# Start-up of the kernel: order of the first-norm row pipeline on ScalarE and VectorE, and the first index projection on TensorE

A Trainium2 kernel in raw Bass, reviewed for correctness before it was run.

## The reference

~~~python
import jax, jax.numpy as jnp
from jax import lax
import numpy as np
D_MODEL = 1024
BATCH = 1
SEQ = 1024
DEPTH = 1
DEC_BATCH = 1
DEC_SEQ = 32
PAST_LEN = 128
CHUNK = 64
HEAD_DIM = 64
D_CONV = D_MODEL // 2
CONV_W = 3
SWA_HEADS = 8
SWA_KV = 2
WINDOW = 128
DSA_HEADS = 8
DSA_KV = 2
TOPK_MAX = 256
IDX_HEADS = 4
IDX_DIM = 64
QBLK = 128
D_FF = 2816
FFN_CONV_W = 3
EPS = 1e-6
NEG = -1e30
SCALE = HEAD_DIM ** -0.5
IDX_SCALE = IDX_DIM ** -0.5
SPLIT_SIZES = [D_CONV, D_CONV, D_CONV,
               SWA_HEADS * HEAD_DIM, SWA_KV * HEAD_DIM, SWA_KV * HEAD_DIM,
               DSA_HEADS * HEAD_DIM, DSA_KV * HEAD_DIM, DSA_KV * HEAD_DIM,
               IDX_HEADS * IDX_DIM, IDX_DIM, IDX_HEADS,
               D_MODEL, D_MODEL, D_MODEL]
SPLIT_POINTS = [int(v) for v in np.cumsum(SPLIT_SIZES)[:-1]]
P_IN = int(sum(SPLIT_SIZES))
kernel_name = 'hybrid_streaming_encoder_step'
def rmsnorm(x, g):
    x32 = x.astype(jnp.float32)
    y = x32 * lax.rsqrt(jnp.mean(x32 * x32, axis=-1, keepdims=True) + EPS)
    return y.astype(x.dtype) * g
def causal_dwconv(u, buf, w):
    T = u.shape[1]
    full = jnp.concatenate([buf.astype(u.dtype), u], axis=1)
    y = full[:, 0:T] * w[0]
    for j in range(1, w.shape[0]):
        y = y + full[:, j:j + T] * w[j]
    return y, full[:, T:]
def sink_softmax(s, sink):
    m = jnp.maximum(jnp.max(s, axis=-1, keepdims=True), sink)
    e = jnp.exp(s - m)
    return e / (jnp.sum(e, axis=-1, keepdims=True) + jnp.exp(sink - m))
def swa_prompt(q, k, v, sinks):
    b, T = q.shape[:2]
    nc = T // CHUNK
    nw = WINDOW // CHUNK
    G = SWA_HEADS // SWA_KV
    pad = ((0, 0), (WINDOW, 0), (0, 0), (0, 0))
    kp = jnp.pad(k, pad).reshape(b, nc + nw, CHUNK, SWA_KV, HEAD_DIM)
    vp = jnp.pad(v, pad).reshape(b, nc + nw, CHUNK, SWA_KV, HEAD_DIM)
    kw = jnp.concatenate([kp[:, j:j + nc] for j in range(nw + 1)], axis=2)
    vw = jnp.concatenate([vp[:, j:j + nc] for j in range(nw + 1)], axis=2)
    slot_off = jnp.arange((nw + 1) * CHUNK) // CHUNK - nw
    valid = (jnp.arange(nc)[:, None] + slot_off[None, :]) >= 0
    qc = q.reshape(b, nc, CHUNK, SWA_KV, G, HEAD_DIM)
    s = jnp.einsum('bcqkgd,bcskd->bckgqs', qc, kw).astype(jnp.float32) * SCALE
    s = jnp.where(valid[None, :, None, None, None, :], s, NEG)
    p = sink_softmax(s, sinks.astype(jnp.float32).reshape(1, 1, SWA_KV, G, 1, 1))
    o = jnp.einsum('bckgqs,bcskd->bcqkgd', p.astype(v.dtype), vw)
    return o.reshape(b, T, SWA_HEADS * HEAD_DIM), k[:, T - WINDOW:], v[:, T - WINDOW:]
def swa_step(q, k, v, k_buf, v_buf, sinks):
    b, T = q.shape[:2]
    G = SWA_HEADS // SWA_KV
    kall = jnp.concatenate([k_buf.astype(k.dtype), k], axis=1)
    vall = jnp.concatenate([v_buf.astype(v.dtype), v], axis=1)
    qg = q.reshape(b, T, SWA_KV, G, HEAD_DIM)
    s = jnp.einsum('bqkgd,bskd->bkgqs', qg, kall).astype(jnp.float32) * SCALE
    p = sink_softmax(s, sinks.astype(jnp.float32).reshape(1, SWA_KV, G, 1, 1))
    o = jnp.einsum('bkgqs,bskd->bqkgd', p.astype(v.dtype), vall)
    n = k_buf.shape[1]
    return o.reshape(b, T, SWA_HEADS * HEAD_DIM), kall[:, -n:], vall[:, -n:]
def select_keys(qi, ki, wi, ok, topk):
    logits = jax.nn.relu(jnp.einsum('bqhd,bsd->bqhs', qi, ki).astype(jnp.float32) * IDX_SCALE)
    score = jnp.einsum('bqhs,bqh->bqs', logits, wi.astype(jnp.float32) * (IDX_HEADS ** -0.5))
    if ok is None:
        _, idx = lax.top_k(score, topk)
        valid = jnp.ones(idx.shape, dtype=bool)
    else:
        okb = jnp.broadcast_to(ok, score.shape)
        _, idx = lax.top_k(jnp.where(okb, score, NEG), topk)
        valid = jnp.take_along_axis(okb, idx, axis=-1)
    return idx, valid
def sparse_attend(q, k, v, idx, valid):
    b, Q = q.shape[:2]
    G = DSA_HEADS // DSA_KV
    kg = jax.vmap(lambda kk, ii: kk[ii])(k, idx)
    vg = jax.vmap(lambda vv, ii: vv[ii])(v, idx)
    qg = q.reshape(b, Q, DSA_KV, G, HEAD_DIM)
    s = jnp.einsum('bqkgd,bqskd->bqkgs', qg, kg).astype(jnp.float32) * SCALE
    s = jnp.where(valid[:, :, None, None, :], s, NEG)
    p = jax.nn.softmax(s, axis=-1)
    o = jnp.einsum('bqkgs,bqskd->bqkgd', p.astype(v.dtype), vg)
    return o.reshape(b, Q, DSA_HEADS * HEAD_DIM)
def dsa_prompt(q, k, v, qi, ki, wi):
    b, T = q.shape[:2]
    nblk = T // QBLK
    topk = min(TOPK_MAX, T // 4)
    key_chunk = jnp.arange(T) // CHUNK
    def to_blocks(a):
        return jnp.moveaxis(a.reshape((b, nblk, QBLK) + a.shape[2:]), 1, 0)
    def block(args):
        qb, qib, wib, bi = args
        t = bi * QBLK + jnp.arange(QBLK)
        ok = key_chunk[None, :] <= (t // CHUNK)[:, None]
        idx, valid = select_keys(qib, ki, wib, ok, topk)
        return sparse_attend(qb, k, v, idx, valid)
    o = lax.map(block, (to_blocks(q), to_blocks(qi), to_blocks(wi), jnp.arange(nblk)))
    return jnp.moveaxis(o, 0, 1).reshape(b, T, DSA_HEADS * HEAD_DIM)
def dsa_step(q, k, v, qi, ki, wi, k_past, v_past, ki_past):
    kall = jnp.concatenate([k_past.astype(k.dtype), k], axis=1)
    vall = jnp.concatenate([v_past.astype(v.dtype), v], axis=1)
    kiall = jnp.concatenate([ki_past.astype(ki.dtype), ki], axis=1)
    topk = min(TOPK_MAX, kall.shape[1] // 4)
    idx, valid = select_keys(qi, kiall, wi, None, topk)
    return sparse_attend(q, kall, vall, idx, valid)
def layer(x, is_prompt, conv_a_buf, swa_k_buf, swa_v_buf, dsa_k_past, dsa_v_past, idx_k_past, ffn_buf,
          norm_mix, w_in, conv_a, w_a_out, attn_sinks, w_swa_o, w_dsa_o, w_out,
          norm_ffn, w_gate, w_up, conv_ffn, w_down):
    b, T, _ = x.shape
    h = rmsnorm(x, norm_mix)
    (a_b, a_c, a_x, qb, kb, vb, qc, kc, vc, qi, ki, wi, g_a, g_b, g_c) = jnp.split(h @ w_in, SPLIT_POINTS, axis=-1)
    y_conv, new_conv_a = causal_dwconv(a_c * a_x, conv_a_buf, conv_a)
    br_a = (a_b * y_conv) @ w_a_out
    qb = qb.reshape(b, T, SWA_HEADS, HEAD_DIM)
    kb = kb.reshape(b, T, SWA_KV, HEAD_DIM)
    vb = vb.reshape(b, T, SWA_KV, HEAD_DIM)
    if is_prompt:
        o_b, new_swa_k, new_swa_v = swa_prompt(qb, kb, vb, attn_sinks)
    else:
        o_b, new_swa_k, new_swa_v = swa_step(qb, kb, vb, swa_k_buf, swa_v_buf, attn_sinks)
    br_b = o_b @ w_swa_o
    qc = qc.reshape(b, T, DSA_HEADS, HEAD_DIM)
    kc = kc.reshape(b, T, DSA_KV, HEAD_DIM)
    vc = vc.reshape(b, T, DSA_KV, HEAD_DIM)
    qi = qi.reshape(b, T, IDX_HEADS, IDX_DIM)
    if is_prompt:
        o_c = dsa_prompt(qc, kc, vc, qi, ki, wi)
    else:
        o_c = dsa_step(qc, kc, vc, qi, ki, wi, dsa_k_past, dsa_v_past, idx_k_past)
    br_c = o_c @ w_dsa_o
    merged = jax.nn.sigmoid(g_a) * br_a + jax.nn.sigmoid(g_b) * br_b + jax.nn.sigmoid(g_c) * br_c
    x = x + merged @ w_out
    h2 = rmsnorm(x, norm_ffn)
    g_conv, new_ffn = causal_dwconv(h2 @ w_gate, ffn_buf, conv_ffn)
    x = x + (jax.nn.silu(g_conv) * (h2 @ w_up)) @ w_down
    return x, new_conv_a, new_swa_k, new_swa_v, kc, vc, ki, new_ffn
def setup_inputs(seed: int = 0) -> dict:
    key = jax.random.key(seed)
    ks = jax.random.split(key, 24)
    def nrm(k, shape, scale):
        return jax.random.normal(k, shape, jnp.float32) * scale
    swa_cache = min(WINDOW, PAST_LEN)
    return {
        'x_prompt': nrm(ks[0], (BATCH, SEQ, D_MODEL), 1.0),
        'x_sample': nrm(ks[1], (DEC_BATCH, DEC_SEQ, D_MODEL), 1.0),
        'state_conv_a': nrm(ks[2], (DEPTH, DEC_BATCH, CONV_W - 1, D_CONV), 0.5),
        'cache_swa_k': nrm(ks[3], (DEPTH, DEC_BATCH, swa_cache, SWA_KV, HEAD_DIM), 1.0),
        'cache_swa_v': nrm(ks[4], (DEPTH, DEC_BATCH, swa_cache, SWA_KV, HEAD_DIM), 1.0),
        'cache_dsa_k': nrm(ks[5], (DEPTH, DEC_BATCH, PAST_LEN, DSA_KV, HEAD_DIM), 1.0),
        'cache_dsa_v': nrm(ks[6], (DEPTH, DEC_BATCH, PAST_LEN, DSA_KV, HEAD_DIM), 1.0),
        'cache_idx_k': nrm(ks[7], (DEPTH, DEC_BATCH, PAST_LEN, IDX_DIM), 1.0),
        'state_ffn_conv': nrm(ks[8], (DEPTH, DEC_BATCH, FFN_CONV_W - 1, D_FF), 1.0),
        'norm_mix': 1.0 + nrm(ks[9], (DEPTH, D_MODEL), 0.1),
        'w_in': nrm(ks[10], (DEPTH, D_MODEL, P_IN), D_MODEL ** -0.5),
        'conv_a': nrm(ks[11], (DEPTH, CONV_W, D_CONV), 0.5),
        'w_a_out': nrm(ks[12], (DEPTH, D_CONV, D_MODEL), D_CONV ** -0.5),
        'attn_sinks': nrm(ks[13], (DEPTH, SWA_HEADS), 0.5),
        'w_swa_o': nrm(ks[14], (DEPTH, SWA_HEADS * HEAD_DIM, D_MODEL), (SWA_HEADS * HEAD_DIM) ** -0.5),
        'w_dsa_o': nrm(ks[15], (DEPTH, DSA_HEADS * HEAD_DIM, D_MODEL), (DSA_HEADS * HEAD_DIM) ** -0.5),
        'w_out': nrm(ks[16], (DEPTH, D_MODEL, D_MODEL), D_MODEL ** -0.5),
        'norm_ffn': 1.0 + nrm(ks[17], (DEPTH, D_MODEL), 0.1),
        'w_gate': nrm(ks[18], (DEPTH, D_MODEL, D_FF), D_MODEL ** -0.5),
        'w_up': nrm(ks[19], (DEPTH, D_MODEL, D_FF), D_MODEL ** -0.5),
        'conv_ffn': nrm(ks[20], (DEPTH, FFN_CONV_W, D_FF), 0.5),
        'w_down': nrm(ks[21], (DEPTH, D_FF, D_MODEL), D_FF ** -0.5),
        'norm_final': 1.0 + nrm(ks[22], (D_MODEL,), 0.1),
    }
def reference(x_prompt, x_sample, state_conv_a, cache_swa_k, cache_swa_v, cache_dsa_k, cache_dsa_v,
              cache_idx_k, state_ffn_conv, norm_mix, w_in, conv_a, w_a_out, attn_sinks, w_swa_o,
              w_dsa_o, w_out, norm_ffn, w_gate, w_up, conv_ffn, w_down, norm_final):
    xp, xs = x_prompt, x_sample
    p_ca, p_sk, p_sv, p_dk, p_dv, p_ik, p_fc = [], [], [], [], [], [], []
    s_ca, s_sk, s_sv, s_dk, s_dv, s_ik, s_fc = [], [], [], [], [], [], []
    for i in range(DEPTH):
        lw = (norm_mix[i], w_in[i], conv_a[i], w_a_out[i], attn_sinks[i], w_swa_o[i], w_dsa_o[i],
              w_out[i], norm_ffn[i], w_gate[i], w_up[i], conv_ffn[i], w_down[i])
        zb_a = jnp.zeros((xp.shape[0], CONV_W - 1, D_CONV), xp.dtype)
        zb_f = jnp.zeros((xp.shape[0], FFN_CONV_W - 1, D_FF), xp.dtype)
        xp, ca, sk, sv, dk, dv, ik, fc = layer(xp, True, zb_a, None, None, None, None, None, zb_f, *lw)
        p_ca.append(ca); p_sk.append(sk); p_sv.append(sv); p_dk.append(dk)
        p_dv.append(dv); p_ik.append(ik); p_fc.append(fc)
        xs, ca, sk, sv, dk, dv, ik, fc = layer(xs, False, state_conv_a[i], cache_swa_k[i], cache_swa_v[i],
                                               cache_dsa_k[i], cache_dsa_v[i], cache_idx_k[i],
                                               state_ffn_conv[i], *lw)
        s_ca.append(ca); s_sk.append(sk); s_sv.append(sv); s_dk.append(dk)
        s_dv.append(dv); s_ik.append(ik); s_fc.append(fc)
    y_prompt = rmsnorm(xp, norm_final)
    y_sample = rmsnorm(xs, norm_final)
    return (y_prompt, y_sample,
            jnp.stack(p_ca), jnp.stack(p_sk), jnp.stack(p_sv), jnp.stack(p_dk), jnp.stack(p_dv),
            jnp.stack(p_ik), jnp.stack(p_fc),
            jnp.stack(s_ca), jnp.stack(s_sk), jnp.stack(s_sv), jnp.stack(s_dk), jnp.stack(s_dv),
            jnp.stack(s_ik), jnp.stack(s_fc))
_drawn_inputs = setup_inputs
def setup_inputs(seed=0):
    import zlib
    import numpy as np
    out = dict(_drawn_inputs(seed))
    spreads = {}
    factors = {'attn_sinks': 45.146}
    for name, (base, spread) in spreads.items():
        noise = np.random.default_rng([zlib.crc32(name.encode()), seed]).standard_normal(out[name].shape)
        drawn = base * np.exp(spread * noise) if base else spread * noise
        out[name] = __import__('jax').numpy.asarray(drawn.astype(out[name].dtype))
    for name, factor in factors.items():
        out[name] = (out[name] * factor).astype(out[name].dtype)
    return out
~~~

## The kernel before

This version passed the check below.

Parts that the change does not touch are left out, as marked.

~~~python
from contextlib import ExitStack, contextmanager
import concourse.bass as bass
from concourse import mybir
ALU = mybir.AluOpType
ACT = mybir.ActivationFunctionType
F32 = mybir.dt.float32
F32R = mybir.dt.float32r
BF16 = mybir.dt.bfloat16
P = 128
D = 1024
KT = D // P
SEQ, DEC = 1024, 32
TOK = SEQ + DEC
BANK = 512
NB = 3
PIECE = TOK // NB
NT = SEQ // P
D_CONV = 512
CT = D_CONV // P
HD = 64
NH, NKV = 8, 2
NJ = NH // NKV
PAST = 128
CHUNK = 64
TOPK, TOPK_S = 256, (PAST + DEC) // 4
IDXH = 4
D_FF = 2816
FT = D_FF // P
DOWN_GROUPS = (5, 6, 5, 6)
EPS = 1e-6
NEG = -1e30
TAKEN = -3.0e38
SCALE = HD ** -0.5
C_AB, C_AC, C_AX = 0, 512, 1024
C_QB, C_KB, C_VB = 1536, 2048, 2176
C_QC, C_KC, C_VC = 2304, 2816, 2944
C_QI, C_KI, C_WI = 3072, 3328, 3392
C_G = 3396
J_IDX = 0
J_A = J_IDX + 4
J_GA = J_A + 3 * CT
J_B = J_GA + KT + 2
J_WG = J_B + NJ + 2
J_GB = J_WG + KT - 2
J_C = J_GB + 2 * KT
J_SG = J_C + NJ + 2
J_BC = J_SG + NB * KT
J_WO = J_BC + KT
J_FFN = J_WO + KT
J_DOWN = {0: J_FFN + 2, 2: J_FFN + 2 + KT}
J_END = J_DOWN[2] + KT
Q_A11, Q_A12, Q_S2, Q_S1, Q_S3, Q_S4, Q_A22 = range(7)
NQ = 7
KH = KT // 2
HALF = TOK // 2
QP = HALF // 2
HALVED = (1, 3)
PAIRS = KT // 2
KD = 3
DOWN_ORDER = (Q_A11, Q_S1, Q_S2, Q_S4, Q_S3, Q_A12, Q_A22)
LATE_ROWS, EARLY_ROWS = range(HALF // P + 1, SEQ // P + 1), range(HALF // P + 1)
V_NORM, V_CA, V_CF = 0, KT, KT + 3 * CT
V_NF = V_CF + 3 * FT
VEC_ROWS = V_NF + KT
S_CA, S_CF = 0, 2 * CT
S_ROWS = S_CF + 2 * FT
N_CA, N_CF = 0, 4 * CT
N_COLS = N_CF + 4 * FT
SEL = [i for i in range(NT) if (i + 1) * P > TOPK]
SEL_AT = {}
# ... lines 71 to 74 left out
SEL_COLS = _at
assert sorted(SEL_AT) == SEL
PACKED = SEL_AT[2]
TILES = (0, 1, 3, 4, 5, 6, 7, 2)
LAST_ROUNDS = {3: (1, 1, 1, 1), 4: (1, 1, 1, 1), 5: (2, 2, 2, 2), 6: (2, 2, 2, 2), 7: (3, 3, 2, 0)}
assert sum(map(sum, LAST_ROUNDS.values())) == TOPK // 8
ROUNDS = ((0, 240), (240, 720), (720, TOK))
SPARSE_ORDER = (0, 1, 4, 5, 6, 7, 3, 2)
MM_US = 0.461e-3
FIRST_SLOTS = {(-1, 0): KT, (-1, 1): 3}
# ... lines 85 to 116 left out
SPARSE_SLOTS = sparse_slots()
def rows_of(i):
    return P if i < NT else DEC
LATE_GATES = list(range(2, KT))
UNITS = KT // 2
STEPS_W = 1 + NT * NKV * 2
EARLY_UNITS = (UNITS, UNITS - 1)
# ... lines 124 to 153 left out
def build(nc, ins, outs):
    with ExitStack() as ctx:
        def sem(name):
            return ctx.enter_context(nc.semaphore(name))
        base = (nc.sbuf_base + 63) // 64 * 64
        UNIT = 4 * TOK
        def place(name, shape, dt, units, extra=0):
            return nc.alloc_sbuf_tensor_at(name, shape, dt, offset=base + int(units * UNIT) + extra)
        H_HI = place("h_hi", [P, KT, TOK], F32R, 0)
        X2 = place("residual", [P, KT, TOK], F32, 0)
        H_LO = place("h_lo", [P, KT, TOK], F32R, 8)
        G_HI = place("h2_hi", [P, KT, TOK], F32R, 8)
        MACC = place("merge_sum", [P, KT, TOK], F32, 16)
        M_HI = place("merged_hi", [P, KT, TOK], F32R, 16)
        HN = place("h_rows", [P, 3, D], F32, 16)
        NG = place("norm_mix_rows", [P, D], F32, 16, 3 * 4 * D)
        XJ = place("x_squares", [P, D], F32, 16, 4 * 4 * D)
        XIN = place("x_rows", [P, NT + 1, D], F32, 24)
        Y = place("y", [P, NT + 1, D], F32, 24)
        XR = place("x_rows_again", [P, NT + 1, D], F32, 24)
        A_HI = place("a_hi", [P, CT, TOK], F32R, 24)
        A_LO = place("a_lo", [P, CT, TOK], F32R, 28)
        QI = place("idx_q_parts", [P, IDXH, TOK], F32R, 16)
        KI = place("idx_k", [P, TOK], F32, 20)
        KI_HI = place("idx_k_hi", [P, TOK], F32R, 21)
        KI_LO = place("idx_k_lo", [P, TOK], F32R, 22)
        WIT = place("idx_w", [IDXH, TOK], F32, 23)
        Q_HI = place("q_hi", [P, NJ, TOK], F32R, 24)
        K_LO0 = place("k_lo0", [P, SEQ], F32R, 29)
        K_HI0 = place("k_hi0", [P, SEQ], F32R, 28)
        Q_LO = place("q_lo", [P, NJ, TOK], F32R, 30)
        O_HI = place("attn_hi", [P, NJ, TOK], F32R, 24)
        O_LO = place("attn_lo", [P, NJ, TOK], F32R, 30)
        O_SUM = place("attn_sum", [P, NJ, TOK], F32, 30)
        G_LO = place("h2_lo", [P, KT, TOK], F32R, 24)
        MASK = place("key_mask", [P, SEL_COLS], F32, 34)
        MASK16 = place("key_mask_16", [P, SEL_COLS], BF16, 34)
        MASK_T = place("key_mask_copy", [P, D], BF16, 38, 14336)
        GATE0 = place("gates_round0", [P, KT, ROUNDS[0][1]], F32, 34, 2 * PACKED)
        assert 2 * PACKED + 4 * KT * ROUNDS[0][1] <= 4 * PACKED
        GATES = place("gates_in_h", [P, 2 * KT, TOK], F32, 0)
        S_SB = place("idx_scores", [P, 2, D], F32, 38, 4608)
        KI_ROWS = place("idx_k_rows", [P, NT + 1, HD], F32, 38, 4608 + 8192)
        M_LO = place("merged_lo", [P, KT, TOK], F32R, 34)
        D_AT = {2: (16, 18), 1: (20, 32), 3: (34, 36), 4: (38, 40)}
        D_RAW = {d: place(f"mix{d}", [P, KH, HALF], F32, low) for d, (_, low) in D_AT.items()}
        D_HI = {d: place(f"mix{d}_hi", [P, KH, HALF], F32R, high) for d, (high, _) in D_AT.items()}
        D_LO = {d: place(f"mix{d}_lo", [P, KH, HALF], F32R, low) for d, (_, low) in D_AT.items()}
        F_AT = (16, 18, 20, 32, 34)
        F_HI = [place(f"ffn_hi{at}", [P, TOK], F32R, at) for at in F_AT]
        F_LO = [place(f"ffn_lo{at}", [P, TOK], F32R, at + 1) for at in F_AT]
        F_RAW = [place(f"ffn{at}", [P, TOK], F32, at + 1) for at in F_AT]
# ... lines 206 to 208 left out
        SPOTS = [int(at * UNIT) + h * UNIT // 2 for at in (14, 15, *range(24, 32), *range(38, 42)) for h in range(2)]
        SPOTS += [42 * UNIT + 3 * 4256, 42 * UNIT + 3 * 4256 + UNIT // 2]
        E_HI, E_LO, E_RAW = {}, {}, {}
# ... lines 212 to 216 left out
        SSQ = place("square_sums", [P, TOK], F32, 16)
        SQ = place("squares", [P, TOK], F32, 17)
        SQ_LAST = place("squares_last", [P, TOK], F32, 33)
        SQ_LATE = place("squares_last_late", [P, HALF], F32, 32)
        XG_A = place("y_columns", [P, KH, TOK], F32, 18)
        XG_B = place("y_columns_late", [P, KH, TOK], F32, 34)
        STATES = place("state_rows_out", [P, P], F32, 22, 3 * 4 * KH * P)
        F_OUT = nc.dram_tensor("ffn_tiles", (FT, P, TOK), F32, kind="Internal").ap()
        V_IN = place("vector_rows", [P, P], F32, 34)
        S_IN = place("state_rows", [P, P], F32, 34, 512)
        T0 = place("t0", [P, TOK + 4], F32, 42)
        T1 = place("t1", [P, TOK + 4], F32, 42, 4256)
        U = place("conv_in", [P, TOK + 4], F32, 42, 2 * 4256)
        T3 = place("t3", [P, TOK + 4], F32, 42, 3 * 4256)
        QS2 = place("sample_idx_q", [P, 2, P], F32, 42, 8704 + 1664)
        WS = place("sample_idx_w", [IDXH, P], F32, 42, 8704 + 2688)
        KSI = place("sample_idx_keys", [P, PAST + DEC], F32, 42, 8704)
        KCI = place("cache_idx_k_rows", [P, P], F32, 42, 8704 + 640)
        V_PARTS = place("v_parts", [P, NT, NKV * P], F32R, 38)
        PT_HI = place("probs_t_hi", [P, 2, BANK], F32R, 38, 8192)
        PT_LO = place("probs_t_lo", [P, 2, BANK], F32R, 38, 8192 + 4096)
        PT_S = place("probs_t_sample", [P, 2, BANK], F32, 38, 8192)
        K_T = place("k_columns", [P, TOK], F32, 38)
        V_T = place("v_columns", [P, TOK], F32, 38, 8192)
        PR = place("probs", [P, 4 * D], F32, 38, 16384)
        LATE = place("late_gates", [P, 2, NB, PIECE], F32, 38, 16384 + 2112)
        K_ROWS = place("k_rows", [P, NT + 1, P], F32, 38, 16384 + 2112)
        V_ROWS = place("v_rows", [P, NT + 1, P], F32, 38, 16384 + 2112 + 4608)
        KC = place("cache_k_rows", [P, P], F32, 38, 16384 + 2112 + 9216)
        KS = place("sample_k", [P, PAST + DEC], F32, 38, 32768)
        QS = place("sample_q", [P, P], F32, 38, 32768 + 640)
        wbase = 42 * UNIT + 4 * 4256
        RAW = place("w_raw", [P, 2, KT, P], F32, 0, wbase)
        WHI = place("w_hi", [P, 2, KT, P], F32R, 0, wbase + 8192)
        WLO = place("w_lo", [P, 2, KT, P], F32R, 0, wbase + 16384)
        WIN = place("w_raw_in_lo", [P, 2, KT, P], F32, 0, wbase + 16384)
        K_HI1 = place("k_hi1", [P, SEQ], F32R, 0, wbase)
        K_LO1 = place("k_lo1", [P, SEQ], F32R, 0, wbase + 4096)
        K_HI, K_LO = (K_HI0, K_HI1), (K_LO0, K_LO1)
# ... lines 256 to 259 left out
        QB = 4 * KH * P
        Q_HI_AT = [wbase + 8192 + QB * q for q in range(4)] + [spare(1, 3), spare(0, 0), spare(0, 1)]
        Q_LO_AT = [wbase + 16384 + QB * q for q in range(4)] + [22 * UNIT + 3 * QB, spare(1, 0), spare(1, 1)]
        WQ_HI = [quarter(f"quarter_hi{q}", F32R, at) for q, at in enumerate(Q_HI_AT)]
        WQ_LO = [quarter(f"quarter_lo{q}", F32R, at) for q, at in enumerate(Q_LO_AT)]
# ... lines 265 to 269 left out
        DB = 4 * KD * P
        DQ_HI, DQ_LO = {}, {}
# ... lines 272 to 277 left out
        DSUM = {Q_S1: quarter("down_sum1", F32, 42 * UNIT + DB * 6, KD * P),
# ... lines 279 to 289 left out
        IDENT = keep("ident", P)
        ONES = keep("ones", 1)
        VEC = keep("vectors", VEC_ROWS + S_ROWS)
        NEW = keep("new_states", N_COLS)
        MASK0 = keep("mask_causal", 2 * P)
        MASKW = keep("mask_window", 2 * P)
        MASK_S = keep("mask_sample", PAST + DEC)
        WI = keep("idx_w_rows", IDXH * (NT + 1))
        SINK = keep("sinks", NH)
        SINK_S = keep("sinks_sample", NKV)
        TOP8 = keep("top8", 24)
        NEG_SINK = keep("sinks_negated", NH + NKV)
        STAT = keep("softmax_stats", 3 * 6 * 2)
        VC = keep("cache_v_rows", P)
        VS = keep("sample_v_rows", P)
        SS = keep("norm_stats", 4 * 12)
# ... lines 306 to 310 left out
        PS = ctx.enter_context(nc.psum_tensor("ps", [P, 8, BANK], F32))
# ... lines 312 to 400 left out
        Y_PAIR, Z_PAIR = 0, 2
# ... lines 402 to 417 left out
        SUMS = (Q_S1, Q_S2, Q_S4, Q_S3)
# ... lines 419 to 441 left out
        Y_BY = {5: "act", 6: "dve", 7: "act", 8: "dve", 0: "act", 1: "dve", 2: "act", 3: "dve", 4: "act"}
        Y_ORDER = list(Y_BY)
# ... lines 444 to 524 left out
        X_BATCHES = [(0, 2), (2, 4), (4, 6), (6, NT + 1)]
        R_IDX_C, R_IDX_W, R_IDX_K = 0, 1, 2
        R_B_C, R_B_V = 5, 7
        R_C_C, R_C_V = 10, 14
        TRIPLES = [(0, 4), (4, 8), (8, 9)]
        K_LAST = [(NT - 1, NT + 1)]
        SCORED = [NT, SEL[3], SEL[0], SEL[5], SEL[1], SEL[2], SEL[4]]
        SLOTS = ([(0, t) for t in (5, 6, 7)] + [(m, t) for m in (1, 2) for t in range(KT)]
# ... lines 533 to 535 left out
        SELECTS_A = {5: 5, 6: 1, 7: 5, 8: 5, 9: 1, 10: 5, 11: 4}
        block = ctx.enter_context(nc.Block())
        @block.sync
        def _(sp):
# ... lines 540 to 555 left out
            def free(n0, i, k):
                sp.wait_ge(lo_ready, n0 + 2 * i + k - 2)
                apart(sp)
            def free_slot(n0, i, k):
                sp.wait_ge(job_done, n0 + 2 * i + k - 2)
                apart(sp)
            def load(k, dst_src):
# ... lines 563 to 636 left out
            load(1, plain(1, columns(w_o, P)))
            sp.wait_ge(job_done, J_WO - 1)
            for i in range(0, NT, 2):
                src = ins["x_prompt"][0, i * P:(i + 2) * P, :].rearrange("(t p) d -> p t d", p=P)
# ... lines 641 to 650 left out
            def load_quarters(f, half):
                if f == 1:
                    sp.wait_ge(lo_ready, J_FFN + half)
                else:
                    sp.wait_ge(sums_ready, sums_before(f))
# ... lines 656 to 681 left out
            def load_pair(m):
# ... lines 683 to 686 left out
                for half in range(2):
                    if p == 0:
                        sp.wait_ge(lo_ready, J_DOWN[g - 1] + KT - 2 + half)
                    f0 = first_of(g)
                    for a in (0, KD):
# ... lines 692 to 727 left out
            load_pair(0)
            sp.wait_ge(job_done, J_DOWN[0] + KT - 1)
            for t in range(DOWN_GROUPS[2]):
                load_tile(2, t)
# ... lines 732 to 757 left out
        def _(pool):
# ... lines 759 to 775 left out
            def split(n0, i, k, raw=RAW, tiles=KT):
                pool.wait_ge(hi_ready, n0 + 2 * i + k)
                nc.gpsimd.tensor_tensor(WLO[:, k, 0:tiles, :], raw[:, k, 0:tiles, :], WHI[:, k, 0:tiles, :].bitcast(F32),
                                        ALU.subtract).then_inc(lo_ready, 1)
            def split_half(q, part):
                k, tiles = q % 2, slice(KT // 2 * part, KT // 2 * (part + 1))
                if part == 0:
                    pool.wait_ge(hi_half, q - 1)
                else:
                    pool.wait_ge(hi_ready, J_SG + q)
                nc.gpsimd.tensor_tensor(WLO[:, k, tiles, :], WIN[:, k, tiles, :], WHI[:, k, tiles, :].bitcast(F32),
                                        ALU.subtract).then_inc(lo_half if part == 0 else lo_ready, 1)
            def gates(n0):
                with pool.Fori(0, KT) as j:
# ... lines 790 to 800 left out
            for n in range(J_B + 1, J_WG + 1):
                split(0, n // 2, n % 2, RAW if n < J_B + 2 else WIN)
                if n == J_B + 1:
                    pool.wait_ge(job_done, J_B - 1)
                    pool.wait_ge(a_lo, CT + 1)
                    load(KC[:, :], kv(ins["cache_swa_k"][0, 0]), side_in[1])
# ... lines 807 to 871 left out
            add(KT - 1)
            pool.wait_ge(job_done, J_GB + 1)
            pool.wait_ge(stored[1], 16 * 6)
            load(KC[:, :], kv(ins["cache_dsa_k"][0, 0]), side_in[2])
# ... lines 876 to 903 left out
            def mix_early(j):
                pool.wait_ge(job_done, J_WO + 1)
                pool.wait_ge(taken[j % 2], evicted(J_WO + j))
                nc.gpsimd.tensor_tensor(D_RAW[1][:, j, :], X2[:, j, HALF:TOK], X2[:, j, 0:HALF],
# ... lines 908 to 927 left out
            def pair_sums(m):
# ... lines 929 to 945 left out
                if p == 0:
                    pool.wait_ge(job_done, last)
                else:
                    pool.wait_ge(pair_done, pair_count(m - 1, Q_S3))
# ... lines 950 to 986 left out
            pool.wait_ge(states_out, 16 * 4)
        @block.tensor
        def _(pe):
            def project(n0, i, k, hi, lo, tiles=KT, rows=P, ready=None, between=None, order=None, pieces=None):
                pe.wait_ge(lo_ready, n0 + 2 * i + k)
                if not (isinstance(i, int) and n0 + 2 * i + k <= 2):
                    pe.wait_ge(taken[k], n0 // 2 + i + k - 1)
                for m, t in enumerate(order or range(tiles)):
                    if ready:
                        pe.wait_ge(ready[0], ready[1] + m + 1)
                    for w, x in ((WHI, hi), (WHI, lo), (WLO, hi)):
                        for b, (a, e) in enumerate(pieces or [(b * PIECE, (b + 1) * PIECE) for b in range(NB)]):
                            last = nc.tensor.matmul(
                                PS[0:rows, NB * k + b, 0:e - a], w[:, k, t, 0:rows], x[:, t, a:e],
                                start=m == 0 and w is WHI and x is hi,
                                stop=m == tiles - 1 and w is WLO)
                    if m == tiles - 1:
                        last.then_inc(job_done, 1)
                    if between and m in between:
                        between[m]()
            def transpose(out, in_, s=None):
                r = in_.shape[0]
                p0 = in_.start_partition()
                last = nc.tensor.transpose(out, in_, IDENT[p0:p0 + r, p0:p0 + r])
                if s is not None:
                    last.then_inc(s, 1)
            pe.wait_ge(const_ready, 2)
            for i in range(NT + 1):
                r = rows_of(i)
                pe.wait_ge(h_rows, i + 1)
                if i >= 3:
                    pe.wait_ge(h_lo, i - 2)
                for j in range(KT):
                    transpose(PS[:, 2 * (i % 3) + j // 4, (j % 4) * P:(j % 4) * P + r],
                              HN[0:r, i % 3, j * P:(j + 1) * P], h_t if j == KT - 1 else None)
            pe.wait_ge(misc_in, 16 * 7)
            transpose(PS[:, 6, 0:VEC_ROWS], V_IN[0:VEC_ROWS, :])
            transpose(PS[:, 6, P:P + S_ROWS], S_IN[0:S_ROWS, :], tables_t)
            pe.wait_ge(h_lo, NT + 1)
            for n in range(1, J_A):
                project(J_IDX, n // 2, n % 2, H_HI, H_LO, rows=HD + IDXH if n == 3 else P)
            def idx_cached():
                pe.wait_ge(side_in[0], 32)
                pe.wait_ge(tables_ready, 1)
                transpose(PS[:, 6, 0:P], KCI[:, :], rows_t)
            def idx_weights():
                pe.wait_ge(taken[1], 2)
                pe.wait_ge(staged, 1)
                for i in SEL:
                    transpose(PS[:, 7, IDXH * i:IDXH * (i + 1)], WIT[:, i * P:(i + 1) * P])
                transpose(PS[:, 7, IDXH * NT:IDXH * (NT + 1)], WS[:, :], rows_t)
            def idx_rows(m):
                a, b = TRIPLES[m]
                pe.wait_ge(rows_out, R_IDX_K + m - 1)
                for i in range(a, b):
                    r = rows_of(i)
                    transpose(PS[0:r, 6 + m % 2, (i - a) * HD:(i - a + 1) * HD],
                              KI[0:HD, i * P:i * P + r], rows_t if i == b - 1 else None)
            def idx_score(c):
# ... lines 1046 to 1049 left out
                    pe.wait_ge(staged, 3)
                else:
                    pe.wait_ge(idx_relu, c)
                p0 = HD * (h % 2)
                for a in range(0, n, BANK):
                    b = min(a + BANK, n)
                    out = PS[:, 6 + a // BANK, 0:b - a]
                    if i == NT:
                        last = nc.tensor.matmul(out, QS2[p0:p0 + HD, h // 2, :], KSI[p0:p0 + HD, a:b],
                                                start=True, stop=True)
                        continue
                    q = QI[:, h, i * P:(i + 1) * P]
                    nc.tensor.matmul(out, q, KI_HI[:, a:b], start=True, stop=False)
                    last = nc.tensor.matmul(out, q, KI_LO[:, a:b], start=False, stop=True)
                last.then_inc(idx_s, 1)
            for m in range(3 * CT):
                scores = {t: lambda c=c: idx_score(c) for c, t in idx_steps(m)}
                if m == 0:
                    scores |= {1: idx_cached, 3: idx_weights}
                if m == 4:
                    scores[7] = lambda: (pe.wait_ge(idx_relu, len(SCORED) * IDXH), idx_rows(0))
                if m == 5:
                    scores |= {1: lambda: idx_rows(1), 3: lambda: idx_rows(2)}
                project(J_A, m // 2, m % 2, H_HI, H_LO, between=scores)
            def gates(n0, hi, lo, ready, count):
                with pe.Fori(0, KT) as j:
                    project(n0, j, 0, H_HI, H_LO)
                    pe.wait_ge(ready, count)
                    project(n0, j, 1, hi, lo, tiles=CT)
            project(J_GA, 0, 0, H_HI, H_LO)
            pe.wait_ge(a_lo, CT + 1)
            for n in range(J_GA + 1, J_B - 1):
                project(0, n // 2, n % 2, A_HI, A_LO, tiles=CT)
            project(J_B - 2, 0, 1, H_HI, H_LO)
            def late_gates():
                for q in range(len(LATE_GATES) * NB):
                    w, p = q // NB, q % NB
                    if p == 0:
                        pe.wait_ge(lo_ready, J_WG + w)
                    if q >= 2:
                        pe.wait_ge(gate_out, 1 + q - 1)
                    for t in range(KT):
                        for wt, x in ((WHI, H_HI), (WHI, H_LO), (WLO, H_HI)):
                            last = nc.tensor.matmul(piece_bank(q), wt[:, w % 2, t, :], piece_at(x, t, p),
                                                    start=t == 0 and wt is WHI and x is H_HI,
                                                    stop=t == KT - 1 and wt is WLO)
                        if t == KT - 1:
                            last.then_inc(job_done if p == NB - 1 else piece_done, 1)
                        if t % 2 == 1:
                            yield
            def sparse_gates():
                for n in range(J_SG, J_BC):
                    a, b = ROUNDS[(n - J_SG) // KT]
                    q = n - J_SG
                    if q < 2:
                        pe.wait_ge(lo_ready, n)
                    else:
                        pe.wait_ge(lo_half, q - 1)
                    if n > J_SG:
                        pe.wait_ge(taken[(n - 1) % 2], evicted(n - 1))
                    for t in range(KT):
                        if t == KT // 2 and q >= 2:
                            pe.wait_ge(lo_ready, n)
                        for wt, x in ((WHI, H_HI), (WHI, H_LO), (WLO, H_HI)):
                            last = nc.tensor.matmul(PS[:, 6, 0:b - a], wt[:, n % 2, t, :], x[:, t, a:b],
                                                    start=t == 0 and wt is WHI and x is H_HI,
                                                    stop=t == KT - 1 and wt is WLO)
                        if t == KT // 2 - 1:
                            last.then_inc(half_done, 1)
                        if t == KT - 1:
                            last.then_inc(job_done, 1)
                        yield
            late, sparse = late_gates(), sparse_gates()
# ... lines 1123 to 1341 left out
            def down_jobs(g):
                nf = DOWN_GROUPS[g]
                for j in range(KT):
                    n, k = J_DOWN[g] + j, j % 2
                    if g == 2 and j == 2:
                        pe.wait_ge(f_out, 2 * (FT - 1) - 1)
                        pe.wait_ge(added, pair_count(PAIRS - 1, Q_A22))
                        transpose(PS[0:N_COLS, 6, 0:P], NEW[:, :], state_t)
                    pe.wait_ge(lo_ready, n)
                    pe.wait_ge(taken[k], evicted(n - 2))
                    if g == 0 and j == 1:
# ... lines 1353 to 1355 left out
                    for t in range(nf):
                        if j == 0:
                            pe.wait_ge(f_lo, jobs_before(g) + t + 1)
                        for w, x in ((WHI, F_HI[t]), (WHI, F_LO[t]), (WLO, F_HI[t])):
                            for b in range(NB):
                                last = nc.tensor.matmul(
                                    PS[:, NB * k + b, 0:PIECE], w[:, k, t, :], x[:, b * PIECE:(b + 1) * PIECE],
                                    start=t == 0 and w is WHI and x is F_HI[t], stop=t == nf - 1 and w is WLO)
                    last.then_inc(job_done, 1)
            def pair_product(m, q, hi, lo, first=False, ready=None, between=None):
                s, p, pair = m // PAIRS, m % PAIRS, pair_banks(m, q)
# ... lines 1367 to 1445 left out
        def _(act):
            def copy(out, in_):
                return nc.scalar.activation(out, in_, ACT.Copy)
            def split(n0, i, k, raw=RAW, tiles=KT):
                act.wait_ge(raw_full[k], 32 * (n0 // 2 + i + k))
                if not (isinstance(i, int) and n0 + 2 * i + k <= 2):
                    act.wait_ge(job_done, n0 + 2 * i + k - 2)
                copy(WHI[:, k, 0:tiles, :], raw[:, k, 0:tiles, :]).then_inc(hi_ready, 1)
            def split_half(q, part):
                k, n, tiles = q % 2, J_SG + q, slice(KT // 2 * part, KT // 2 * (part + 1))
# ... lines 1456 to 1458 left out
                else:
                    act.wait_ge(raw_full[k], 32 * evicted(n))
                    act.wait_ge(job_done, n - 2)
                copy(WHI[:, k, tiles, :], WIN[:, k, tiles, :]).then_inc(hi_half if part == 0 else hi_ready, 1)
            def following(n0, i, k, raw=RAW, tiles=KT):
                split(n0, i, 1, raw, tiles) if k == 0 else split(n0, i + 1, 0, raw, tiles)
            def done(n0, i, k):
                act.wait_ge(job_done, n0 + 2 * i + k)
            def h_high(i):
                r = rows_of(i)
                act.wait_ge(h_t, i + 1)
                src = PS[:, 2 * (i % 3):2 * (i % 3) + 2, :].rearrange("p b (j t) -> p (b j) t", t=P)
                copy(H_HI[:, :, i * P:i * P + r], src[:, :, 0:r]).then_inc(h_hi, 1)
            for i in range(NT + 1):
                r = rows_of(i)
                act.wait_ge(x_in[i], 16)
                if i >= 1:
                    act.wait_ge(x_sq, i)
                else:
                    act.wait_ge(ss_clear, 1)
                nc.scalar.activation(XJ[0:r, :], XIN[0:r, i, :], ACT.Square,
                                     accum_out=ss[0:r, 0, i:i + 1]).then_inc(x_sq, 1)
                if i >= 5:
                    h_high(i - 5)
            for i in range(NT - 4, NT + 1):
                h_high(i)
            act.wait_ge(tables_t, 1)
            copy(VEC[:, 0:VEC_ROWS], PS[:, 6, 0:VEC_ROWS])
            copy(VEC[:, VEC_ROWS:VEC_ROWS + S_ROWS], PS[:, 6, P:P + S_ROWS]).then_inc(tables_ready, 1)
            split(0, 0, 1)
            for n in range(1, J_A):
                i, k = n // 2, n % 2
                following(J_IDX, i, k)
                done(J_IDX, i, k)
                if n < 3:
                    for p0 in (0, HD):
                        rows = slice(p0, p0 + HD)
                        last = nc.scalar.mul(tokens(QI[rows, 2 * (n - 1) + p0 // HD, :]),
                                             PS[rows, NB * k:NB * k + NB, 0:PIECE], SCALE)
                    last.then_inc(idx_hi, 1)
                else:
                    nc.scalar.mul(tokens(WIT[:, :]), PS[HD:HD + IDXH, NB * k:NB * k + NB, 0:PIECE], IDXH ** -0.5)
                    copy(tokens(KI[0:HD, :]), group(k, HD))
                    copy(tokens(KI_HI[HD:P, :]), group(k, HD))
                    copy(tokens(KI_HI[0:HD, :]), group(k, HD)).then_inc(idx_hi, 1)
            def idx_relus(m):
                if m == 0:
                    act.wait_ge(rows_t, R_IDX_C + 1)
# ... lines 1507 to 1530 left out
            for m in range(3 * CT):
                i, k, t = m // 2, m % 2, m // 3
                following(J_A, i, k)
                if m % 3 == 0 and t > 0:
                    a_high(t - 1)
                idx_relus(m)
                done(J_A, i, k)
                if m % 3 == 0:
                    act.wait_ge(a_lo, t + 1)
# ... lines 1540 to 1589 left out
            def attention_jobs(n0, side, r_c, k_tiles):
# ... lines 1591 to 1596 left out
                act.wait_ge(taken[0], n0 // 2)
                act.wait_ge(lo_ready, n0)
                for g in range(NKV):
                    last = copy(K_HI[g][own[g], :], K_T[own[g], 0:SEQ])
# ... lines 1601 to 1778 left out
            def quarter_high(f, q):
# ... lines 1780 to 1787 left out
                else:
                    act.wait_ge(job_done, J_FFN if q in (Q_A11, Q_A12) else J_FFN + 1)
                copy(WQ_HI[q][:, :], src).then_inc(q_hi_ready, 1)
            def snap(f, m):
# ... lines 1792 to 1816 left out
            def pair_high(m, *which):
                jobs = J_DOWN[HALVED[m // PAIRS] - 1]
                for q in which:
# ... lines 1820 to 1823 left out
                    if m % PAIRS == 0 and q in (Q_A11, Q_A12):
                        act.wait_ge(job_done, jobs + KT - 2)
                    elif m % PAIRS == 0 and q in (Q_S3, Q_A22):
                        act.wait_ge(job_done, jobs + KT - 1)
                    elif m > 0:
                        act.wait_ge(pair_done, pair_count(m - 1, q))
# ... lines 1830 to 1847 left out
            split(J_FFN, 0, 1)
            act.wait_ge(job_done, J_FFN - 1)
            for j in range(KH):
                mix_high(j, 2)
# ... lines 1852 to 1948 left out
        def _(dve):
            step = Steps(dve, vector_step)
            V_ = nc.vector
            def split(n0, i, k):
                dve.wait_ge(hi_ready, n0 + 2 * i + k)
                V_.tensor_tensor(WLO[:, k, :, :], RAW[:, k, :, :], WHI[:, k, :, :].bitcast(F32),
                                 ALU.subtract).then_inc(lo_ready, 1)
            def following(n0, i, k):
                split(n0, i, 1) if k == 0 else split(n0, i + 1, 0)
            def done(n0, i, k):
                dve.wait_ge(job_done, n0 + 2 * i + k)
            def rsqrt(rows, var, power, power_done, n):
                dve.wait_ge(power_done, n)
# ... lines 1962 to 1979 left out
            V_.memset(MASKW[CHUNK:P, 0:CHUNK], NEG)
            def h_low(i):
                r = rows_of(i)
                dve.wait_ge(h_hi, i + 1)
                src = PS[:, 2 * (i % 3):2 * (i % 3) + 2, :].rearrange("p b (j t) -> p (b j) t", t=P)[:, :, 0:r]
                V_.tensor_tensor(H_LO[:, :, i * P:i * P + r], src,
                                 H_HI[:, :, i * P:i * P + r].bitcast(F32), ALU.subtract).then_inc(h_lo, 1)
            done_low = 0
            def x_variance(m):
                a, b = X_BATCHES[m]
                dve.wait_ge(x_sq, b)
                V_.tensor_scalar(ss[:, 1, a:b], ss[:, 0, a:b], 1.0 / D, EPS,
                                 ALU.mult, ALU.add).then_inc(x_var, 1)
            x_variance(0)
            dve.wait_ge(ng_in, 16)
            for m, (a, b) in enumerate(X_BATCHES):
                dve.wait_ge(x_var, m + 1)
                step.mark(rsqrt(P, ss[:, 1, a:b], ss[:, 2, a:b], x_pow, m + 1))
                step.wait()
                for i in range(a, b):
                    r = rows_of(i)
                    if i >= 3:
                        dve.wait_ge(h_t, i - 2)
                    V_.scalar_tensor_tensor(HN[0:r, i % 3, :], XIN[0:r, i, :], ss[0:r, 2, i:i + 1],
                                            NG[0:r, :], ALU.mult, ALU.mult).then_inc(h_rows, 1)
                    if i == a and m + 1 < len(X_BATCHES):
                        x_variance(m + 1)
                    if i >= 2:
                        h_low(i - 2)
                        done_low += 1
            for i in range(done_low, NT + 1):
                h_low(i)
            dve.wait_ge(misc_in, 16 * 7)
            for j in range(NJ):
                V_.tensor_copy(SINK_S[DEC * j:DEC * (j + 1), :], SINK[DEC * j:DEC * (j + 1), j:NH:NJ])
                V_.tensor_scalar(NEG_SINK[DEC * j:DEC * (j + 1), NH:NH + NKV],
                                 SINK[DEC * j:DEC * (j + 1), j:NH:NJ], -1.0, None, ALU.mult)
            step.mark(V_.tensor_scalar(NEG_SINK[:, 0:NH], SINK[:, :], -1.0, None, ALU.mult))
            step.wait()
            for n in range(1, J_A):
                k = n % 2
                dve.wait_ge(idx_hi, n)
                if n == 3:
                    for rows in (slice(0, HD), slice(HD, P)):
                        last = V_.tensor_tensor(tokens(KI_LO[rows, :]), group(k, HD),
                                                tokens(KI_HI[0:HD, :]).bitcast(F32), ALU.subtract)
                    last.then_inc(taken[k], 1)
                    continue
                for p0 in (0, HD):
                    rows, other = slice(p0, p0 + HD), slice(HD - p0, 2 * HD - p0)
                    h = 2 * (n - 1) + p0 // HD
                    V_.scalar_tensor_tensor(tokens(QI[other, h, :]), PS[rows, NB * k:NB * k + NB, 0:PIECE], SCALE,
                                            tokens(QI[rows, h, :]).bitcast(F32), ALU.mult, ALU.subtract)
                at = SEQ - 2 * PIECE
                V_.tensor_scalar(QS2[:, n - 1, :].rearrange("p (r t) -> p r t", t=DEC),
                                 PS[:, NB * k + 2, at:at + DEC].unsqueeze(1).broadcast_to([P, 4, DEC]),
# ... lines 2036 to 2117 left out
            for m in range(3 * CT):
# ... lines 2119 to 2124 left out
                done(J_A, i, k)
                dve.wait_ge(taken[1 - k], J_A // 2 + (m - 1) // 2 + (1 - k))
                conv_input(k, T1)
                dve.wait_ge(taken[k], J_A // 2 + i + k)
                states(t, CT, S_CA, N_CA)
                step.mark(convolve([vec_at(t, V_CA + w * CT) for w in range(3)], T3))
# ... lines 2131 to 2176 left out
            def attention_jobs(n0, side, r_v, *work):
# ... lines 2178 to 2189 left out
                for m in range(NJ + 2):
# ... lines 2191 to 2207 left out
                    if m == 0:
                        dve.wait_ge(q_hi, heads + 1)
                        dve.wait_ge(lo_ready, n0 + 1)
                        own = [slice(HD * g, HD * (g + 1)) for g in range(NKV)]
                        for g in range(NKV):
# ... lines 2213 to 2353 left out
            V_.memset(U[:, 0:2], 0.0)
            dve.wait_ge(lo_ready, J_WO)
            following(J_WO, 0, 0)
            following(J_WO, 0, 1)
# ... lines 2358 to 2376 left out
            def mix_raw(j, d):
                if d == 2:
                    dve.wait_ge(job_done, J_FFN - 1)
                    dve.wait_ge(d_raw[1], j + 1)
                elif d == 4:
# ... lines 2382 to 2446 left out
            def down_low(n, tiles):
                k = n % 2
                dve.wait_ge(hi_ready, n)
                V_.tensor_tensor(WLO[:, k, 0:tiles, :], RAW[:, k, 0:tiles, :], WHI[:, k, 0:tiles, :].bitcast(F32),
                                 ALU.subtract).then_inc(lo_ready, 1)
            def mixed_raw(s, j):
                n = mixed_count(s, j)
# ... lines 2454 to 2495 left out
            def down_add(g, j):
                dve.wait_ge(job_done, J_DOWN[g] + j)
                V_.tensor_tensor(tile_at(X2, j), group(j % 2), tile_at(X2, j), ALU.add).then_inc(taken[j % 2], 1)
            def down_jobs(g):
# ... lines 2500 to 2652 left out
            for k in range(2):
                dve.wait_ge(taken[k], evicted(J_DOWN[2] + KT - 2 + k))
            dve.wait_ge(job_done, J_END - 1)
            last = 2 * PAIRS - 1
            for m in range(PAIRS, 2 * PAIRS):
# ... lines 2658 to 2684 left out
_INS = ["x_prompt", "x_sample", "state_conv_a", "cache_swa_k", "cache_swa_v", "cache_dsa_k", "cache_dsa_v",
        "cache_idx_k", "state_ffn_conv", "norm_mix", "w_in", "conv_a", "w_a_out", "attn_sinks", "w_swa_o",
        "w_dsa_o", "w_out", "norm_ffn", "w_gate", "w_up", "conv_ffn", "w_down", "norm_final"]
_OUTS = [(1, SEQ, D), (1, DEC, D),
# ... lines 2689 to 2692 left out
def kernel(**inputs):
# ... lines 2694 to 2699 left out
    for name in _INS:
        a = _np.ascontiguousarray(inputs[name])
        arrays[f"in_{name}"] = a
        ins[name] = nc.dram_tensor(f"in_{name}", a.shape, _mybir.dt.from_np(a.dtype), kind="ExternalInput").ap()
    outs = [nc.dram_tensor(f"out_{i}", shape, _mybir.dt.float32, kind="ExternalOutput").ap()
# ... lines 2705 to 2709 left out
~~~

## The change

The change shortens the start of the kernel, where the normalised rows are transposed and split into high and low parts before the first projection. The first index projection is written out as three passes, so that its high-by-high products can start once `H_HI` and the first `WHI` are complete, while the low parts `H_LO` and `WLO` are still being made. ScalarE takes the high halves one step earlier and splits the first weight before the last two tiles. VectorE takes the first low half one step earlier to match, and a small transpose of index weights moves one slot later.

~~~diff
--- before.py
+++ after.py
@@ -1021,10 +1021,21 @@
                               HN[0:r, i % 3, j * P:(j + 1) * P], h_t if j == KT - 1 else None)
             pe.wait_ge(misc_in, 16 * 7)
             transpose(PS[:, 6, 0:VEC_ROWS], V_IN[0:VEC_ROWS, :])
             transpose(PS[:, 6, P:P + S_ROWS], S_IN[0:S_ROWS, :], tables_t)
-            pe.wait_ge(h_lo, NT + 1)
-            for n in range(1, J_A):
+            pe.wait_ge(hi_ready, 1)
+            pe.wait_ge(h_hi, NT + 1)
+            for w, x in ((WHI, H_HI), (WHI, H_LO), (WLO, H_HI)):
+                if x is H_LO:
+                    pe.wait_ge(h_lo, NT + 1)
+                if w is WLO:
+                    pe.wait_ge(lo_ready, 1)
+                for t in range(KT):
+                    for b in range(NB):
+                        last = nc.tensor.matmul(PS[:, NB + b, 0:PIECE], w[:, 1, t, :], x[:, t, b * PIECE:(b + 1) * PIECE],
+                                                start=t == 0 and w is WHI and x is H_HI, stop=t == KT - 1 and w is WLO)
+            last.then_inc(job_done, 1)
+            for n in range(2, J_A):
                 project(J_IDX, n // 2, n % 2, H_HI, H_LO, rows=HD + IDXH if n == 3 else P)
             def idx_cached():
                 pe.wait_ge(side_in[0], 32)
                 pe.wait_ge(tables_ready, 1)
@@ -1064,9 +1075,9 @@
                 last.then_inc(idx_s, 1)
             for m in range(3 * CT):
                 scores = {t: lambda c=c: idx_score(c) for c, t in idx_steps(m)}
                 if m == 0:
-                    scores |= {1: idx_cached, 3: idx_weights}
+                    scores |= {1: idx_cached, 4: idx_weights}
                 if m == 4:
                     scores[7] = lambda: (pe.wait_ge(idx_relu, len(SCORED) * IDXH), idx_rows(0))
                 if m == 5:
                     scores |= {1: lambda: idx_rows(1), 3: lambda: idx_rows(2)}
@@ -1477,16 +1488,19 @@
                 else:
                     act.wait_ge(ss_clear, 1)
                 nc.scalar.activation(XJ[0:r, :], XIN[0:r, i, :], ACT.Square,
                                      accum_out=ss[0:r, 0, i:i + 1]).then_inc(x_sq, 1)
-                if i >= 5:
-                    h_high(i - 5)
-            for i in range(NT - 4, NT + 1):
+                if i == 3:
+                    h_high(0)
+                elif i >= 5:
+                    h_high(i - 4)
+            for i in range(NT - 3, NT + 1):
+                if i == NT - 1:
+                    split(0, 0, 1)
                 h_high(i)
             act.wait_ge(tables_t, 1)
             copy(VEC[:, 0:VEC_ROWS], PS[:, 6, 0:VEC_ROWS])
             copy(VEC[:, VEC_ROWS:VEC_ROWS + S_ROWS], PS[:, 6, P:P + S_ROWS]).then_inc(tables_ready, 1)
-            split(0, 0, 1)
             for n in range(1, J_A):
                 i, k = n // 2, n % 2
                 following(J_IDX, i, k)
                 done(J_IDX, i, k)
@@ -2001,12 +2015,12 @@
                     if i >= 3:
                         dve.wait_ge(h_t, i - 2)
                     V_.scalar_tensor_tensor(HN[0:r, i % 3, :], XIN[0:r, i, :], ss[0:r, 2, i:i + 1],
                                             NG[0:r, :], ALU.mult, ALU.mult).then_inc(h_rows, 1)
-                    if i == a and m + 1 < len(X_BATCHES):
+                    if i == (a if m > 0 else b - 1) and m + 1 < len(X_BATCHES):
                         x_variance(m + 1)
-                    if i >= 2:
-                        h_low(i - 2)
+                    if i != 2 and i >= 1:
+                        h_low(done_low)
                         done_low += 1
             for i in range(done_low, NT + 1):
                 h_low(i)
             dve.wait_ge(misc_in, 16 * 7)
~~~

## The check

The check is the build for the chip, then a run in the instruction-level simulator with its race detector on. The run must end, and the outputs must be finite and agree with the reference within bounds. The ways it can end:

A. it passes
B. a data race: two accesses to the same memory (SBUF, PSUM or DRAM) that nothing orders, a PSUM bank conflict among them
C. a semaphore race: a wait that different increments can meet, or an increment or clear that is not ordered with a wait and can change what the wait sees
D. deadlock or hang: instructions wait on each other for ever, whether the build finds the cycle, the simulator stops, or the run times out
E. NaN or inf turns up in an output or on the way
F. wrong values: finite, but they differ from the reference by more than the check allows
G. a read of memory that was never written or still holds another tile's data, or an access out of bounds
H. the build refuses the kernel: no space, an operand or instruction that the hardware rules do not allow, or a check of the builder such as low-precision accumulation
I. the chip stops the program with an error

## The review, before the run

**PSUM banks 3 to 5 at the start of the first projection (least trusted).** The row transposes write `PS[:, 2 * (i % 3) + j // 4, ...]`. Tile 6 uses banks 0 and 1, tile 7 banks 2 and 3, and tile 8 banks 4 and 5.

Each tile has two readers. `h_high(i)` on ScalarE copies the banks into `H_HI`. After `dve.wait_ge(h_hi, i + 1)`, `h_low(i)` on VectorE reads the same PSUM banks again through `src` and subtracts `H_HI`. A bank is therefore free only when `h_lo` has counted its tile.

The old code waited `pe.wait_ge(h_lo, NT + 1)` before any projection. The new code waits `hi_ready >= 1` and `h_hi >= 9`, then issues 24 matmuls (8 `t` by 3 `b`) into `PS[:, NB + b, 0:PIECE]`, which is banks 3, 4 and 5, columns 0 to 351. The `h_lo` wait comes only before the second pass.

Other waits that could order these writes after VectorE's reads:
- The last `h_lo` wait PE has passed is in the transpose loop at `i = 8`, `h_lo >= 6`. It covers `h_low(0)` to `h_low(5)`.
- `hi_ready` and `h_hi` come from ScalarE alone and say nothing about VectorE's reads of tiles 7 and 8.
- `misc_in` comes from loads.

VectorE runs `h_low(0)` at `i = 1`, then `h_low(1)` to `h_low(6)` at `i = 3..8`. `h_low(7)` and `h_low(8)` fall after the loop. `h_low(8)` waits for `h_hi >= 9`, the same event that releases PE, so it cannot have finished by then. It reads columns 0–31, 128–159, 256–287 and 384–415 of banks 4 and 5, and the first three groups lie under the matmul output.

`h_low(7)` handles 1024 elements per partition, while the following `h_high(8)` handles only 256. It is probably still reading bank 3 when PE's `start` matmul overwrites it. This is an unordered write against a read at the same addresses. The Trainium skill's PSUM page also makes a TensorE write beside a VectorE read of one bank and quadrant a collision error. If it were not reported, the low halves of tiles 7 and 8 would be wrong.

**Later jobs.** Job 2 uses banks 0 to 2. By then PE has waited `h_lo >= 9`, so it is safe.

**Accumulation.** `start` is set once per bank, at `t == 0` of the first pass, and `stop` once on the last `WLO` matmul. The three groups sit in separate banks. `job_done` still rises by one for job 1.

**SBUF operands.** `H_HI` is covered by `h_hi >= 9`, `WHI` by `hi_ready >= 1`, `H_LO` by `h_lo >= 9` and `WLO` by `lo_ready >= 1`. All are safe.

**ScalarE counts.** `h_high(0)` runs at `i = 3`, `h_high(1..4)` at `i = 5..8`, then 5 to 8. That is nine calls in order. `split(0, 0, 1)` still runs once and needs only `raw_full[1] >= 32`.

**Deadlock.** `x_variance(1)` needs `x_sq >= 4`, and Square 3 precedes `h_high(0)`. `x_variance(2)` needs Square 5, behind `h_high(0)` only. `x_variance(3)`, at VectorE's `i = 4`, needs Square 8, behind `h_high(3)`. That needs row 3 transposed, hence `h_rows >= 4` and `h_lo >= 1`, both already met. For tiles 4 to 8 PE needs `h_lo >= 2..6`, and VectorE supplies each in time. No cycle was found.

**HN slots.** `h_t >= i - 2` still guards the three slots.

**VectorE low counts.** Seven calls run in the loop and two after it, in order, so `h_lo` reaches 9.

**`idx_weights` from slot 3 to 4.** The closure and its waits are unchanged, and `rows_t` keeps its order after `idx_cached`.

**Numerics.** Only the summation order of job 1 changes.

Chances: A 4%, B 89%, C 1%, D 1%, E 0.5%, F 3%, G 0.5%, H 0.5%, I 0.5%.

Forecast: B

## The result

The version failed with a data race.

~~~text
PsumBankConflict: PSUM bank conflict (core 0): PE WRITE(ps) and the earlier DVE READ(ps) both use PSUM bank 3, partitions 0-31, and nothing orders them: the earlier instruction is DVE instruction #44 and engine PE is only synchronized with DVE instructions through #42. Two engines may not access one 2048-byte PSUM bank within the same 32-partition quadrant at the same time, reads included and whether or not their bytes overlap (here partitions 0-127 on DVE and 0-127 on PE): the bank is one single-ported RAM per partition and the hardware does not arbitrate. On trn2 the NEFF runs to completion and NRT reports TRAINIUM_NC_ERROR_TYPE_PSUM_COLLISION (NRT_EXEC_COMPLETED_WITH_ERR, code 1004), a colliding read can return corrupted data and a colliding Activation or DVE write is mostly dropped; measured for every pairing of a PE write, an Activation read or write and a DVE read or write in one block, clean across quadrants and across banks. Order the two with a semaphore wait, or put them on different banks. (neuron-cc's scheduler fences such pairs, in a pass concourse does not run; Tile serializes the accesses to each PSUM bank.)
Prior Instruction I-18051 : DVE TensorTensor wait:S[h_hi]>=8 out=[dt.float32r@h_lo_51_set+896:[[8448, 128], [1056, 8], [1, 128]]] in=[dt.float32@ps_set+1024:[[4096, 128], [1, 1024]], dt.float32@h_hi_49_set+896:[[8448, 128], [1056, 8], [1, 128]]] op=AluOpType.subtract  update:S[h_lo]++1
Current Instruction I-2358 :  PE Matmult wait:S[h_hi]>=9 out=[dt.float32@ps_set+1536:[[4096, 128], [1, 352]]] in=[dt.float32r@h_hi_49_set:[[8448, 128], [1, 352]], dt.float32r@w_hi_190_set+1024:[[2048, 128], [1, 128]]] start_tensor_calc=True stop_tensor_calc=False tile_size=(128, 128) tile_position=(0, 0) 
~~~

## The repair

A later version passed the same check. Against the failing version:

~~~diff
--- before.py
+++ after.py
@@ -1018,21 +1018,20 @@
                     pe.wait_ge(h_lo, i - 2)
                 for j in range(KT):
                     transpose(PS[:, 2 * (i % 3) + j // 4, (j % 4) * P:(j % 4) * P + r],
                               HN[0:r, i % 3, j * P:(j + 1) * P], h_t if j == KT - 1 else None)
             pe.wait_ge(misc_in, 16 * 7)
             transpose(PS[:, 6, 0:VEC_ROWS], V_IN[0:VEC_ROWS, :])
             transpose(PS[:, 6, P:P + S_ROWS], S_IN[0:S_ROWS, :], tables_t)
             pe.wait_ge(hi_ready, 1)
             pe.wait_ge(h_hi, NT + 1)
+            pe.wait_ge(h_lo, NT + 1)
             for w, x in ((WHI, H_HI), (WHI, H_LO), (WLO, H_HI)):
-                if x is H_LO:
-                    pe.wait_ge(h_lo, NT + 1)
                 if w is WLO:
                     pe.wait_ge(lo_ready, 1)
                 for t in range(KT):
                     for b in range(NB):
                         last = nc.tensor.matmul(PS[:, NB + b, 0:PIECE], w[:, 1, t, :], x[:, t, b * PIECE:(b + 1) * PIECE],
                                                 start=t == 0 and w is WHI and x is H_HI, stop=t == KT - 1 and w is WLO)
             last.then_inc(job_done, 1)
             for n in range(2, J_A):
                 project(J_IDX, n // 2, n % 2, H_HI, H_LO, rows=HD + IDXH if n == 3 else P)
~~~

## Why

**What the waits cover.** The row transposes put tile `i` in banks `2 * (i % 3)` and the next one. Tile 6 lies in banks 0 and 1, tile 7 in banks 2 and 3, and tile 8 in banks 4 and 5. ScalarE reads each tile in `h_high`. VectorE then reads the same PSUM again in `h_low`, as the `src` of its subtract.

Job 1 writes `PS[:, NB + b, 0:PIECE]`, that is banks 3, 4 and 5. The old `pe.wait_ge(h_lo, NT + 1)` did two things at once. It said that `H_LO` was complete, and that VectorE had finished with banks 0 to 5.

The change moved that wait under `if x is H_LO:`, after the first 24 matmuls. It kept the first meaning and dropped the second. The new `pe.wait_ge(h_hi, NT + 1)` counts only ScalarE's reads.

**Reading the message.** The earlier instruction is `h_low(7)`. Its output starts at 896 = 7 × 128 in `h_lo`, it waits for `h_hi` >= 8, and its PSUM input starts at 1024 = 2 × 512 and runs 1024 elements, so it covers banks 2 and 3.

The later instruction is the first matmul of the first pass, with `t = 0` and `b = 0`. Its output starts at 1536 = 3 × 512 and takes 352 columns of bank 3. It waits for `h_hi` >= 9.

**Why PE is synchronized only through #42.** VectorE's tail runs in this order: the row product for `i = 8` (which raises `h_rows` to 9), then `h_low(6)` in the same trip, then `h_low(7)` and `h_low(8)` after the loop. If `h_low(7)` is #44, the row product is #42 and `h_low(6)` is #43.

In its trip for `i = 8`, PE waits `h_rows` >= 9, which reaches #42, and `h_lo` >= 6, which reaches only `h_low(5)`. No wait before the matmul reaches #44.

By the code, `h_low(8)` on banks 4 and 5 was equally unordered against the matmuls with `b = 1` and `b = 2`. The run reported only the first pair.

**The repair.** One move removes the fault: `pe.wait_ge(h_lo, NT + 1)` goes back in front of the loop over passes. `h_lo` reaches 9 only after all nine `h_low` reads have completed, so job 1's first write to bank 3, 4 or 5 follows them all. This is a cure by real ordering.

The removed `if x is H_LO:` block became redundant. So did `pe.wait_ge(h_hi, NT + 1)`, because `h_low(8)` itself waits for `h_hi` >= 9; the repair leaves it in place.

The price is the overlap of the high-by-high pass with the making of `H_LO`. The late wait for `lo_ready` stays, so that pass can still run while `WLO` is being made.

The ScalarE order, the VectorE order, the `x_variance` condition and the `idx_weights` slot are unchanged in the version that passed, so they are not part of the fault. Giving job 1 other banks so as to keep the overlap was not run.

## On a chip

It can do harm on a chip. The Trainium skill's PSUM page states that a TensorE write and a VectorE read meeting in one bank and quadrant raise `PSUM_COLLISION`, with status 1004, and that the colliding reads mostly return wrong data, which here would be the low halves of tiles 7 and 8. Whether these instructions would actually overlap in time was not run on a chip.

## The review in hindsight

The review was right, and named the wait, the banks and the reader. The deciding step was to treat `h_low` as a second reader of the transpose banks: "A bank is therefore free only when `h_lo` has counted its tile." From there it compared banks 3 to 5 of job 1 with tiles 7 and 8 and found only `h_lo >= 6` behind the matmul.

There is a gap. Its list of waits that might order the two leaves out `pe.wait_ge(h_rows, i + 1)`, whose increments also come from VectorE and which in fact carries PE furthest, to #42. It does not help, because the row product for `i = 8` stands before `h_low(6)` in the same trip, but that suspicion should have been closed by this order of lines.

The phrase "It is probably still reading bank 3" argues from speed. The missing wait alone already settles the matter.

## What to carry to other kernels

When a wait on a producer's semaphore is moved later or split, list everything it ordered. A wait for "the result is ready" may also be the only proof that the producer has finished reading a PSUM bank that is about to be overwritten. If two engines read one bank and quadrant, a write there by a third engine needs the completion of both. To see how far a wait reaches, find the last instruction it covers in the other compute engine's program order (DMAs do not complete in issue order), and include every semaphore which that engine raises, as well as those which a third engine raises after its own wait on that engine.
